# A change to a kernel

A Trainium2 kernel in Tile for eight cores. Each change is traced through the code before it is run; then its result is given, and at the end why.

## The reference

~~~python
import jax, jax.numpy as jnp
from jax import lax
import numpy as np
D_MODEL = 1024
BATCH = 1
SEQ = 512
DEPTH = 1
MIX_WIDTH = D_MODEL
CONV_WIDTH = MIX_WIDTH // 2
CONV_GROUPS = 8
CONV_K = 3
MLSTM_HEADS = 4
MLSTM_V_DIM = (MIX_WIDTH - CONV_WIDTH) // MLSTM_HEADS
MLSTM_QK_DIM = MLSTM_V_DIM // 2
CHUNK = 128
D_FF = 2816
FFN_RESIDUAL_SCALE = 0.5
EPS = 1e-6
NEG_INF = -1e30
IN_SIZES = (CONV_WIDTH, CONV_WIDTH, CONV_WIDTH,
            MLSTM_HEADS * MLSTM_QK_DIM, MLSTM_HEADS * MLSTM_QK_DIM,
            MLSTM_HEADS * MLSTM_V_DIM, MLSTM_HEADS * MLSTM_V_DIM,
            2 * MLSTM_HEADS, 2 * MLSTM_HEADS)
W_IN_COLS = sum(IN_SIZES)
kernel_name = "hybrid_conv_mlstm_macaron_sandwich_encoder"
def rmsnorm(x, g):
    x32 = x.astype(jnp.float32)
    y = x32 * lax.rsqrt(jnp.mean(x32 * x32, axis=-1, keepdims=True) + EPS)
    return (y * g.astype(jnp.float32)).astype(x.dtype)
def swiglu(x, w_in, w_out):
    gate, up = jnp.split(x @ w_in, 2, axis=-1)
    return (jax.nn.silu(gate) * up) @ w_out
def mlstm_chunkwise(q, k, v, li, lf):
    B, H, S, DK = q.shape
    DV = v.shape[-1]
    NC = S // CHUNK
    q = q.reshape(B, H, NC, CHUNK, DK)
    k = k.reshape(B, H, NC, CHUNK, DK)
    v = v.reshape(B, H, NC, CHUNK, DV)
    li = li.reshape(B, H, NC, CHUNK)
    lf = lf.reshape(B, H, NC, CHUNK)
    b = jnp.cumsum(lf, axis=-1)
    g = b[..., -1]
    causal = jnp.tril(jnp.ones((CHUNK, CHUNK), dtype=bool))
    D = jnp.where(causal, b[..., :, None] - b[..., None, :] + li[..., None, :], NEG_INF)
    m_intra = jnp.max(D, axis=-1)
    w = g[..., None] - b + li
    m_chunk = jnp.max(w, axis=-1)
    e = jnp.exp(w - m_chunk[..., None])
    C_chunk = jnp.einsum('bhcl,bhclk,bhclv->bhckv', e, k, v)
    n_chunk = jnp.einsum('bhcl,bhclk->bhck', e, k)
    def step(carry, inp):
        C, n, m = carry
        g_c, Cc, nc, mc = inp
        m_new = jnp.maximum(g_c + m, mc)
        a = jnp.exp(g_c + m - m_new)
        s = jnp.exp(mc - m_new)
        C_new = a[..., None, None] * C + s[..., None, None] * Cc
        n_new = a[..., None] * n + s[..., None] * nc
        return (C_new, n_new, m_new), (C, n, m)
    init = (jnp.zeros((B, H, DK, DV), jnp.float32),
            jnp.zeros((B, H, DK), jnp.float32),
            jnp.full((B, H), NEG_INF, jnp.float32))
    xs = (jnp.moveaxis(g, 2, 0), jnp.moveaxis(C_chunk, 2, 0),
          jnp.moveaxis(n_chunk, 2, 0), jnp.moveaxis(m_chunk, 2, 0))
    _, (C_prev, n_prev, m_prev) = lax.scan(step, init, xs)
    C_prev = jnp.moveaxis(C_prev, 0, 2)
    n_prev = jnp.moveaxis(n_prev, 0, 2)
    m_prev = jnp.moveaxis(m_prev, 0, 2)
    m_inter = b + m_prev[..., None]
    m_t = jnp.maximum(m_inter, m_intra)
    P = jnp.exp(D - m_t[..., None]) * jnp.einsum('bhctk,bhcsk->bhcts', q, k)
    inter = jnp.exp(m_inter - m_t)
    numer = inter[..., None] * jnp.einsum('bhctk,bhckv->bhctv', q, C_prev) \
        + jnp.einsum('bhcts,bhcsv->bhctv', P, v)
    denom = inter * jnp.einsum('bhctk,bhck->bhct', q, n_prev) + jnp.sum(P, axis=-1)
    h = numer / jnp.maximum(jnp.abs(denom), jnp.exp(-m_t))[..., None]
    return h.reshape(B, H, S, DV)
def mixer(xn, w_in, conv_w, conv_b, gate_i_bias, gate_f_bias, head_gain, w_out):
    Bsz, S, _ = xn.shape
    H, DK, DV = MLSTM_HEADS, MLSTM_QK_DIM, MLSTM_V_DIM
    split_points = [int(p) for p in np.cumsum(IN_SIZES)[:-1]]
    bg, cg, hc, q, k, v, o, ig, fg = jnp.split(xn @ w_in, split_points, axis=-1)
    u = cg * hc
    u = lax.conv_general_dilated(u, conv_w[:, None, :].astype(u.dtype), window_strides=(1,),
                                 padding=[(1, 1)], dimension_numbers=('NWC', 'WIO', 'NWC'),
                                 feature_group_count=CONV_WIDTH)
    y_conv = bg * (u + conv_b.astype(u.dtype))
    def heads(t, d):
        return t.reshape(Bsz, S, H, d).transpose(0, 2, 1, 3).astype(jnp.float32)
    qh = heads(q, DK) * (DK ** -0.5)
    kh = heads(k, DK)
    vh = heads(v, DV)
    li = (ig.astype(jnp.float32) + gate_i_bias.astype(jnp.float32)).reshape(Bsz, S, 2, H).transpose(2, 0, 3, 1)
    lf = jax.nn.log_sigmoid(fg.astype(jnp.float32) + gate_f_bias.astype(jnp.float32)).reshape(Bsz, S, 2, H).transpose(2, 0, 3, 1)
    h_fwd = mlstm_chunkwise(qh, kh, vh, li[0], lf[0])
    flip = lambda t: jnp.flip(t, axis=2)
    h_bwd = flip(mlstm_chunkwise(flip(qh), flip(kh), flip(vh), flip(li[1]), flip(lf[1])))
    h = h_fwd + h_bwd
    h = h * lax.rsqrt(jnp.mean(h * h, axis=-1, keepdims=True) + EPS) \
        * head_gain.astype(jnp.float32).reshape(H, 1, DV)
    h = h.transpose(0, 2, 1, 3).reshape(Bsz, S, H * DV).astype(xn.dtype)
    y_mlstm = jax.nn.sigmoid(o) * h
    return jnp.concatenate([y_conv, y_mlstm], axis=-1) @ w_out
def setup_float32(seed: int = 0) -> dict:
    key = jax.random.key(0)
    ks = jax.random.split(key, 20)
    H = MLSTM_HEADS
    def nrm(k, shape, scale):
        return jax.random.normal(k, shape, jnp.float32) * scale
    def gain(k, n):
        return 1.0 + 0.05 * jax.random.normal(k, (DEPTH, n), jnp.float32)
    f_bias = jnp.tile(jnp.linspace(3.0, 6.0, H, dtype=jnp.float32), 2)[None, :] + nrm(ks[12], (DEPTH, 2 * H), 0.1)
    return {
        'x': jax.random.normal(ks[0], (BATCH, SEQ, D_MODEL), jnp.float32),
        'norm_ffn1_pre': gain(ks[1], D_MODEL),
        'norm_ffn1_post': gain(ks[2], D_MODEL),
        'w_ffn1_in': nrm(ks[3], (DEPTH, D_MODEL, 2 * D_FF), D_MODEL ** -0.5),
        'w_ffn1_out': nrm(ks[4], (DEPTH, D_FF, D_MODEL), D_FF ** -0.5),
        'norm_mix_pre': gain(ks[5], D_MODEL),
        'norm_mix_post': gain(ks[6], D_MODEL),
        'w_mix_in': nrm(ks[7], (DEPTH, D_MODEL, W_IN_COLS), D_MODEL ** -0.5),
        'conv_w': nrm(ks[8], (DEPTH, CONV_K, CONV_WIDTH), CONV_K ** -0.5),
        'conv_b': nrm(ks[9], (DEPTH, CONV_WIDTH), 0.02),
        'gate_i_bias': nrm(ks[10], (DEPTH, 2 * H), 0.1),
        'gate_f_bias': f_bias,
        'mlstm_norm': gain(ks[11], H * MLSTM_V_DIM),
        'w_mix_out': nrm(ks[13], (DEPTH, MIX_WIDTH, D_MODEL), MIX_WIDTH ** -0.5),
        'norm_ffn2_pre': gain(ks[14], D_MODEL),
        'norm_ffn2_post': gain(ks[15], D_MODEL),
        'w_ffn2_in': nrm(ks[16], (DEPTH, D_MODEL, 2 * D_FF), D_MODEL ** -0.5),
        'w_ffn2_out': nrm(ks[17], (DEPTH, D_FF, D_MODEL), D_FF ** -0.5),
    }
def reference_float32(x, norm_ffn1_pre, norm_ffn1_post, w_ffn1_in, w_ffn1_out,
              norm_mix_pre, norm_mix_post, w_mix_in, conv_w, conv_b,
              gate_i_bias, gate_f_bias, mlstm_norm, w_mix_out,
              norm_ffn2_pre, norm_ffn2_post, w_ffn2_in, w_ffn2_out):
    for l in range(DEPTH):
        h = swiglu(rmsnorm(x, norm_ffn1_pre[l]), w_ffn1_in[l], w_ffn1_out[l])
        x = x + FFN_RESIDUAL_SCALE * rmsnorm(h, norm_ffn1_post[l])
        h = mixer(rmsnorm(x, norm_mix_pre[l]), w_mix_in[l], conv_w[l], conv_b[l],
                  gate_i_bias[l], gate_f_bias[l], mlstm_norm[l], w_mix_out[l])
        x = x + rmsnorm(h, norm_mix_post[l])
        h = swiglu(rmsnorm(x, norm_ffn2_pre[l]), w_ffn2_in[l], w_ffn2_out[l])
        x = x + FFN_RESIDUAL_SCALE * rmsnorm(h, norm_ffn2_post[l])
    return x
_drawn_inputs = setup_float32
def setup_float32(seed=0):
    import zlib
    import numpy as np
    out = dict(_drawn_inputs(seed))
    spreads = {}
    factors = {'conv_b': 4.499, 'gate_i_bias': 8.0, 'mlstm_norm': 3.206, 'norm_ffn2_post': 3.637}
    for name, (base, spread) in spreads.items():
        noise = np.random.default_rng([zlib.crc32(name.encode()), seed]).standard_normal(out[name].shape)
        drawn = base * np.exp(spread * noise) if base else spread * noise
        out[name] = __import__('jax').numpy.asarray(drawn.astype(out[name].dtype))
    for name, factor in factors.items():
        out[name] = (out[name] * factor).astype(out[name].dtype)
    return out
def setup_inputs():
    return {k: jnp.asarray(v).astype(jnp.bfloat16) for k, v in setup_float32(0).items()}
def reference(**inputs):
    out = reference_float32(**{k: v.astype(jnp.float32) for k, v in inputs.items()})
    return jax.tree.map(lambda v: v.astype(jnp.bfloat16), out)
~~~

## The kernel

This version passes the check below. Parts that the changes do not touch are left out, as marked.

~~~python
from contextlib import contextmanager
import concourse.bass as bass
from concourse import mybir
from concourse.masks import make_identity
BF = mybir.dt.bfloat16
F32 = mybir.dt.float32
I32 = mybir.dt.int32
ALU = mybir.AluOpType
ACT = mybir.ActivationFunctionType
ET = mybir.EngineType
AX = mybir.AxisListType
G8 = [list(range(8))]
EPS = 1e-6
D = 1024
FF = 352
MS = [128, 128, 96]
LNSET = "natural_log_exp_and_others"
SILUSET = "silu_and_others"
DOUBLE = {
    "hT", "sg", "gs", "ur", "pnsq", "pnl", "pnr", "pn_z", "pn_xg", "pn_zg", "rsq", "ur_c", "bg_c", "prsq", "prl", "prr", "pr_g", "pr_xn0", "pr_xn1", "E", "den", "hx", "hh", "hs", "hj",
    "hl", "hr", "yt", "xb", "xf0", "xf1", "cgs", "eo_", "fn_xs", "fn_l", "fn_ss", "fn_r",
}
def input_shard_spec():
    r = ("core_a", "core_b", "hbm")
    return {"w_ffn1_out": (None, r, None), "w_ffn2_out": (None, r, None)}
PARTS = [[(0, 4), (4, 4)], [(0, 4), (4, 2), (6, 2)]]
class K:
    def __init__(self, tc, ins, outs):
        self.tc, self.nc, self.ins, self.out = tc, tc.nc, ins, outs[0]
    def pt(self, tag, shape, dtype=F32):
        return self.psum.tile(shape, dtype, name=f"ps_{tag}", tag=tag, bufs=6 if tag == "big" else 2)
    def wt(self, name, shape, dtype=F32):
        return self.work.tile(shape, dtype, name=name, tag=name, bufs=2 if name in DOUBLE else 1)
    def ct(self, name, shape, dtype=F32):
        return self.const.tile(shape, dtype, name=name)
    def warm(self, n, tag="big", cols=512, one=False):
        for i in range(n):
            if not (one and i):
                p = self.pt(tag, [128, cols])
            self.nc.tensor.matmul(p[:], lhsT=self.onesb[:], rhs=self.wz[:, 0:cols], start=True, stop=True)
    def load_ffn_in(self, name, tile, ks):
        w = self.ins[name]
        for k in ks:
            for gu in range(2):
                src = w[0, 256 * k : 256 * (k + 1), bass.ds(self.pid * FF + gu * 2816, FF)]
                self.nc.sync.dma_start(out=tile[:, 2 * k : 2 * k + 2, gu, :], in_=src.rearrange("(k p) f -> p k f", p=128))
    def load_ffn_out(self, name, tile):
        nc, w = self.nc, self.ins[name]
        nc.sync.dma_start(out=tile[:, 0:2, :], in_=w[0, 0:256, :].rearrange("(k p) f -> p k f", p=128))
        nc.sync.dma_start(out=tile[0:96, 2, :], in_=w[0, 256:352, :])
    def ldx(self, c, hfs):
        for hf in hfs:
            r = 384 - 128 * c if hf else 128 * c
            self.nc.sync.dma_start(out=self.xt[c][hf][:], in_=self.ins["x"][0, r : r + 128, :])
    def load_x(self):
        self.xt = [[self.ct(f"xt{c}{hf}", [128, D], BF) for hf in range(2)] for c in range(2)]
        self.vg = self.ct("vg", [8, 128], BF)
        self.nc.scalar.dma_start(out=self.vg[:], in_=self.ins["norm_ffn1_pre"][0, :].rearrange("(f p) -> f p", p=128))
        self.ldx(0, (0, 1))
# ... lines 60 to 63 left out
        self.w1i = self.ct("w1i", [128, 8, 2, FF], BF)
        self.w1o = self.ct("w1o", [128, 3, D], BF)
# ... lines 66 to 87 left out
        def cols(dst, col, n):
            nc.sync.dma_start(out=dst, in_=wm[0, :, bass.ds(col, n)].rearrange("(k p) f -> p k f", p=128))
        self.wall = self.ct("wall", [128, 8, 260], BF)
        self.wo = self.ct("wo", [128, 8, 128], BF)
# ... lines 92 to 100 left out
    def loads_late(self):
        nc, h = self.nc, self.h
        nc.vector.memset(self.wo[:, :, 0:1], 0.0)
        nc.vector.memset(self.wmo[:, :, 0:1], 0.0)
        wm = self.ins["w_mix_in"]
        for dst, col in ((self.wo[:], h * 128 + 2560),):
            nc.sync.dma_start(out=dst, in_=wm[0, :, bass.ds(col, 128)].rearrange("(k p) f -> p k f", p=128))
        for j in range(2):
            nc.sync.dma_start(out=self.wmo[:, j, :], in_=self.ins["w_mix_out"][0, bass.ds(h * 128 + 512 * j, 128), :])
    def loads2(self):
        nc = self.nc
        nc.vector.memset(self.w1i[:, :, :, 0:1], 0.0)
        nc.vector.memset(self.w1o[:, :, 0:1], 0.0)
        self.load_ffn_in("w_ffn2_in", self.w1i, range(4))
        self.load_ffn_out("w_ffn2_out", self.w1o)
# ... lines 116 to 135 left out
    def setup_small(self):
# ... lines 137 to 142 left out
        nc.vector.tensor_copy(self.vec[:], pv[:])
        nc.vector.tensor_scalar(self.vec[:, 0:8], self.vec[:, 0:8], 0.5, None, ALU.mult)
        nc.vector.tensor_scalar(self.vec[:, 32:40], self.vec[:, 32:40], 0.5, None, ALU.mult)
        self.vec2 = self.ct("vec2", [128, 8], F32)
        nc.vector.tensor_tensor(self.vec2[:], self.vec[:, 16:24], self.vec[:, 24:32], ALU.mult)
# ... lines 148 to 154 left out
    def setup_mixer(self):
        nc = self.nc
        g = nc.gpsimd
        def sel(dst, src, pat, base, cm):
            g.affine_select(out=dst, in_=src, pattern=[[pat, 128]], compare_op=ALU.is_ge, fill=0.0, base=base, channel_multiplier=cm)
# ... lines 160 to 166 left out
        for n, src, st, b, cm in (("X", neg1, 1, 0, -1), ("O", self.onesb, -1, -1, 1), ("Y", neg1, 1, -127, 1)):
            t = self.rowm[n] = self.ct("rowm" + n, [128, 2, 128], BF)
            k = 1 if n == "O" else 0
            sel(t[:, k, :], src[:], st, b, cm)
            g.memset(t[:, 1 - k, :], 1.0 if n == "O" else -1.0)
        self.m32 = self.ct("m32", [128, 32], F32)
        m = self.ct("m32_", [128, 32], F32)
# ... lines 174 to 189 left out
    def setup_mixer2(self):
# ... lines 191 to 203 left out
        for i in range(3):
            nc.gpsimd.tensor_scalar(self.dg[:, i, :], self.identb[:], self.cw[:, i : i + 1], None, ALU.mult)
    def rsqrt_act(self, ss, name, n, shape):
        nc = self.nc
        l = self.wt(name + "l", shape)
        nc.scalar.activation(l[:], ss, ACT.Ln, bias=self.eps[:], scale=1.0 / n)
        r = self.wt(name + "r", shape)
        nc.scalar.activation(r[:], l[:], ACT.Exp, scale=-0.5)
        return r
    def g1(self):
        nc = self.nc
        pg = self.pt("small", [128, 8], BF)
        nc.tensor.transpose(pg[:], self.vg[:], self.identb[0:8, 0:8])
        self.g1c = self.ct("g1c", [128, 8], F32)
        nc.vector.tensor_copy(self.g1c[:], pg[:])
    def transposed(self, c, hfs, plan):
# ... lines 220 to 222 left out
        for hf in hfs:
            idm = self.revb if hf else self.identb
            for f0, n, eng in plan[hf]:
                pt = self.pt("big" if c == 0 else "small", [128, n, 128], BF)
                for f in range(n):
                    nc.tensor.transpose(pt[:, f, :], self.xt[c][hf][:, 128 * (f0 + f) : 128 * (f0 + f) + 128], idm[:])
                parts.append((hf, f0, n, pt, eng))
        for hf, f0, n, pt, eng in parts:
            if eng[0] == "v":
                k = n // len(eng)
                for i in range(0, n, k):
# ... lines 234 to 238 left out
                    )
            else:
                for f in range(n):
                    nc.scalar.activation(
                        x0n[:, f0 + f, 128 * hf : 128 * hf + 128], pt[:, f, :], ACT.Copy, scale=self.g1c[:, f0 + f : f0 + f + 1]
                    )
    def scale_rows(self, c, rs):
# ... lines 246 to 251 left out
        for hf in range(2):
            for i in range(2):
                nc.tensor.matmul(
                    pr[:, 128 * hf : 128 * hf + 128],
                    lhsT=hl[:, i, hf : hf + 1].broadcast_to([128, 128]),
                    rhs=(self.revb if hf else self.identb)[:],
                    start=i == 0,
                    stop=i == 1,
                )
        yield
        nc.vector.tensor_copy(self.rb[c][:], pr[:])
        yield
    def sums(self, c):
        nc = self.nc
        ss = self.wt("fn_ss", [128, 2])
        j = [self.wt(f"fn_j{hf}", [128, D], BF) for hf in range(2)]
        x0, x1 = self.xt[c]
        nc.scalar.activation(j[0][:], x0[:], ACT.Square, accum_out=ss[:, 0:1])
        if c:
            nc.scalar.activation(j[1][:], x1[:], ACT.Square, accum_out=ss[:, 1:2])
        else:
            nc.vector.tensor_tensor_reduce(
                out=j[1][:], in0=x1[:], in1=x1[:], scale=1.0, scalar=0.0, op0=ALU.mult, op1=ALU.add, accum_out=ss[:, 1:2]
            )
        return self.rsqrt_act(ss[:], "fn_", D, [128, 2])
    def glu(self, j, pg, pu, hT, rb):
        nc = self.nc
        m = MS[j]
        sg = self.wt("sg", [128, 256], F32)
        if rb is None:
            nc.scalar.activation(sg[0:m, :], pg[0:m, :], ACT.Silu)
            nc.vector.tensor_tensor(hT[0:m, j, :], pu[0:m, :], sg[0:m, :], ALU.mult)
        else:
            gs = self.wt("gs", [128, 256], F32)
            ur = self.wt("ur", [128, 256], F32)
            nc.vector.tensor_tensor(gs[0:m, :], pg[0:m, :], rb[0:m], ALU.mult)
            nc.scalar.activation(sg[0:m, :], gs[0:m, :], ACT.Silu)
            nc.vector.tensor_tensor(ur[0:m, :], pu[0:m, :], rb[0:m], ALU.mult)
            nc.vector.tensor_tensor(hT[0:m, j, :], ur[0:m, :], sg[0:m, :], ALU.mult)
    def ffn(self, c, xn, wi, wo, send, kouter=None, rha=False, evac="vsvs", rb=None, pre=0, first=None):
        nc = self.nc
        hT = self.wt("hT", [128, 3, 256], BF)
        if kouter is not None:
            ps = [[self.pt("big", [128, 256]) for _ in range(2)] for _ in range(3)]
            def mm(j, gu, k):
                m = MS[j]
                nc.tensor.matmul(
                    ps[j][gu][0:m, :], lhsT=wi[:, k, gu, 128 * j : 128 * j + m], rhs=xn(k), start=k == 0, stop=k == 7
                )
            for k in range(6):
                for j in range(3):
                    for gu in range(2):
                        mm(j, gu, k)
                if k > 2:
                    next(kouter)
            for j in range(3):
                for gu in range(2):
                    for k in (6, 7):
                        mm(j, gu, k)
            for j in range(3):
                self.glu(j, ps[j][0], ps[j][1], hT, rb)
            yield
        else:
            for j in range(3):
                m = MS[j]
                pg = self.pt("big", [128, 256])
                pu = self.pt("big", [128, 256])
                ks = [(gu, k) for gu in range(2) for k in range(8)]
                ends = (8,)
                if first and j == 0:
                    ks = [(gu, k) for k in range(8) for gu in range(2)]
                    ends = (2 * first,)
                for i, (gu, k) in enumerate(ks):
                    if i in ends:
                        yield
                    nc.tensor.matmul(
                        (pg, pu)[gu][0:m, :], lhsT=wi[:, k, gu, 128 * j : 128 * j + m], rhs=xn(k), start=k == 0, stop=k == 7
                    )
                if first and j == 0:
                    yield
                self.glu(j, pg, pu, hT, rb)
                yield
        def put(part, f, n, po, eng):
            f -= PARTS[c][part][0]
            if rha:
                src = po.rearrange("p e (s a) -> p e s a", a=32)
                dst = send[part][:, :, 2 * f : 2 * (f + n), :].rearrange("p s (e h) a -> p e s (h a)", h=2)
            else:
                src = po.rearrange("p e (h s a) -> p (e h) s a", h=2, a=16)
                dst = send[part][:, :, 2 * f : 2 * (f + n), :].rearrange("p s f a -> p f s a")
            if eng == "v":
                nc.vector.tensor_copy(dst, src)
            else:
                nc.scalar.copy(dst, src)
        def mms(po, f, step, js):
            for e in range(step):
                for j in js:
                    m = MS[j]
                    nc.tensor.matmul(
                        po[:, e, :],
                        lhsT=wo[0:m, j, 128 * (f + e) : 128 * (f + e) + 128],
                        rhs=hT[0:m, j, :],
                        start=e == 0 and j == 0,
                        stop=e == step - 1 and j == 2,
                    )
        early = []
        for f2 in range(pre):
            po = self.pt("big", [128, 2, 256])
            mms(po, 2 * f2, 2, (0, 1))
            early.append(po)
        for f2 in range(4):
            part = [i for i, (f, n) in enumerate(PARTS[c]) if f <= 2 * f2 < f + n][0]
            step = 1 if PARTS[c][part][0] == 6 else 2
            for f in range(2 * f2, 2 * f2 + 2, step):
                if f2 < pre:
                    po = early[f2]
                    mms(po, f, step, (2,))
                else:
                    po = self.pt("big", [128, step, 256])
                    mms(po, f, step, range(3))
                put(part, f, step, po[:], evac[f2] if step == 2 else "vs"[f % 2])
            yield
    @contextmanager
    def exchanges(self, dsts):
        with self.tc.collective(replica_groups=G8, shared_outs=dsts, sems=len(dsts)) as cc:
            self.cc, self.sems = cc, list(cc.sems)
            yield
    def exchange(self, parts, **pattern):
        for d, s in parts:
            sem = self.sems.pop(0)
            n = self.cc.remote_dma_broadcast_einops(d, s, remote_sem=sem, **pattern)
            self.cc.wait_inc(sem, n, acquire=[d])
    def a2a(self, recv, send, g=slice(None)):
        self.exchange(
            [(r[:], s[:].rearrange("p s f a -> p s (f a)")) for r, s in zip(recv[g], send[g])], rearrange="R P S F -> S P R F"
        )
    def reduce8(self, c, recv, parts=(0, 1, 2)):
        y = self.pt("small", [128, 8, 32])
        for i, ((f, n), part) in enumerate(zip(PARTS[c], recv)):
            for r in range(8 if i in parts else 0):
                self.nc.tensor.matmul(
                    y[:, f : f + n, :],
                    lhsT=self.identb[:],
                    rhs=part[:, r, :].rearrange("p (f a) -> p f a", a=32),
                    start=r == 0,
                    stop=r == 7,
                )
        return y
    def sum8(self, eng, part, y, name):
        n = part.shape[2]
        a = self.wt(name + "a", [128, 4, n])
        eng.tensor_tensor(a[:], part[:, 0:4, :], part[:, 4:8, :], ALU.add)
        eng.tensor_tensor(a[:, 0:2, :], a[:, 0:2, :], a[:, 2:4, :], ALU.add)
        eng.tensor_tensor(y, a[:, 0, :], a[:, 1, :], ALU.add)
    def reduce8v(self, c, recv):
        self.r8y = self.wt("r8y", [128, 8, 32])
        for (f, n), part in zip(PARTS[c], recv):
            self.sum8(self.nc.vector, part, self.r8y[:, f : f + n, :].rearrange("p f a -> p (f a)"), "r8")
            yield
    def reduce8p(self, c, recv):
        assert len(recv) == 2
        y0 = self.wt("r8z", [128, 4, 32])
        self.sum8(self.nc.gpsimd, recv[0], y0[:].rearrange("p f a -> p (f a)"), "r8")
        y = self.reduce8(c, recv, (1,))
        return y0, y
    def reduce4(self, c, recv):
        ys = [(slice(0, 4), self.pt("small", [128, 4, 32])), (slice(4, 8), self.pt("big", [128, 4, 32]))]
        for g in range(2):
            y = ys[g][1]
            for hf in range(2):
                for i in range(4):
                    self.nc.tensor.matmul(
                        y[:, :, 16 * hf : 16 * hf + 16],
                        lhsT=self.identb[:],
                        rhs=recv[g][:, 2 * i + hf, :].rearrange("p (f a) -> p f a", a=16),
                        start=i == 0,
                        stop=i == 3,
                    )
        return ys
    def vecb(self, i):
        return self.vec[:, 8 * i : 8 * i + 8].unsqueeze(2).broadcast_to([128, 8, 32])
    def featsum(self, sq):
        ss = self.pt("small", [128, 32])
        for f in range(8):
            self.nc.tensor.matmul(ss[:], lhsT=self.onesb[:], rhs=sq[:, f, :], start=f == 0, stop=f == 7)
        return ss
    def chain_rows(self, c, reduce, recv, gpost, gpre, dst, rows):
        nc = self.nc
        xT = self.xT[c]
        fused = gpost != 0
        if fused:
            xg = self.wt("pn_xg", [128, 8, 32])
            nc.vector.tensor_tensor(xg[:], xT[:], self.vecb(gpre), ALU.mult)
        y = reduce(c, recv)
        sq = self.wt("pnsq", [128, 8, 32], BF)
        z = self.wt("pn_z", [128, 8, 32])
        if isinstance(y, tuple):
            y0, y = y
            nc.gpsimd.tensor_tensor(sq[:, 0:4, :], y0[:], y0[:], ALU.mult)
            nc.gpsimd.tensor_tensor(z[:, 0:4, :], y0[:], self.vecb(gpost)[:, 0:4, :], ALU.mult)
            ys = [(slice(4, 8), y[:, 4:8, :])]
        else:
            ys = y if isinstance(y, list) else [(slice(0, 8), y)]
        for fs, y in ys:
            nc.scalar.activation(sq[:, fs, :], y[:], ACT.Square)
        if fused:
            zg = self.wt("pn_zg", [128, 8, 32])
            for fs, y in ys:
                nc.vector.tensor_tensor(zg[:, fs, :], y[:], self.vec2[:, fs].unsqueeze(2).broadcast_to([128, fs.stop - fs.start, 32]), ALU.mult)
        for fs, y in ys:
            nc.vector.tensor_tensor(z[:, fs, :], y[:], self.vecb(gpost)[:, fs, :], ALU.mult)
        yield
        ss = self.featsum(sq)
        r = self.rsqrt_act(ss[:], "pn", D, [128, 32])
        n = 8 // len(dst)
        xn = [self.wt(f"pr_xr{g}_{n}", [128, n, 32], BF) for g in range(len(dst))]
        x1 = self.xT[c] = self.ct(f"x1_{c}_{gpost}", [128, 8, 32])
        def make_x1():
            nc.vector.tensor_tensor(z[:], z[:], r[:].unsqueeze(1).broadcast_to([128, 8, 32]), ALU.mult)
            nc.vector.tensor_tensor(x1[:], z[:], xT[:], ALU.add)
        if not fused:
            make_x1()
        def scaled(g):
            fs = slice(n * g, n * g + n)
            nc.vector.tensor_tensor(zg[:, fs, :], zg[:, fs, :], r[:].unsqueeze(1).broadcast_to([128, n, 32]), ALU.mult)
        if fused:
            scaled(0)
        for g in range(len(dst)):
            fs = slice(n * g, n * g + n)
            if fused:
                if g + 1 < len(dst):
                    scaled(g + 1)
                nc.vector.tensor_tensor(xn[g][:], zg[:, fs, :], xg[:, fs, :], ALU.add)
            else:
                gv = self.vec[:, 8 * gpre + n * g : 8 * gpre + n * g + n].unsqueeze(2).broadcast_to([128, n, 32])
                nc.vector.tensor_tensor(xn[g][:], x1[:, fs, :], gv, ALU.mult)
        if fused:
            make_x1()
        elif c == 0:
            yield
        for g in range(len(dst)):
            if fused:
                self.exchange([(dst[g], xn[g][:].rearrange("p f a -> p (f a)"))], repeat="R P F -> S P R F")
            else:
                self.exchange([(dst[g], xn[g][:].rearrange("p f (h a) -> p (f h) a", a=16))], repeat="R P F a -> S P F (R a)")
            yield
        sq = self.wt("prsq", [128, 8, 32], BF)
        nc.scalar.activation(sq[:], x1[:], ACT.Square)
        yield
        ss = self.featsum(sq)
        r = self.rsqrt_act(ss[:], "pr", D, [128, 32])
        self.exchange([(rows[:], r[:])], repeat="R P F -> S P R F")
        yield
    def chain(self, c, reduce, recv, gpost, gpre, rsqrt, dst, last=False):
        nc = self.nc
        y = reduce(c, recv)
        ys = y if isinstance(y, list) else [(slice(0, 8), y)]
        sq = self.wt("pnsq", [128, 8, 32], BF)
        z = self.wt("pn_z", [128, 8, 32])
        for fs, y in ys:
            nc.scalar.activation(sq[:, fs, :], y[:], ACT.Square)
        for fs, y in ys:
            nc.vector.tensor_tensor(z[:, fs, :], y[:], self.vecb(gpost)[:, fs, :], ALU.mult)
        yield
        ss = self.featsum(sq)
        r = rsqrt(ss[:], "pn", D, [128, 32])
        rb = r[:].unsqueeze(1).broadcast_to([128, 8, 32])
        nc.vector.tensor_tensor(z[:], z[:], rb, ALU.mult)
        if last:
            xb = self.wt("xb", [128, 8, 32], BF)
            nc.vector.tensor_tensor(xb[:, :, 0:16], z[:, :, 0:16], self.xT[c][:, :, 0:16], ALU.add)
            nc.vector.tensor_tensor(xb[:, :, 16:32][:, :, ::-1], z[:, :, 16:32], self.xT[c][:, :, 16:32], ALU.add)
            yield
            pf = self.pt("small", [32, 8, 128], BF)
            for f in range(8):
                nc.tensor.transpose(pf[:, f, :], xb[:, f, :], self.identb[:])
            xf = [self.wt(f"xf{g}", [32, 512], BF) for g in range(2)]
            nc.vector.tensor_copy(xf[0][:], pf[:, 0:4, :].rearrange("p f c -> p (f c)"))
            nc.scalar.copy(xf[1][:], pf[:, 4:8, :].rearrange("p f c -> p (f c)"))
            out = self.out
            self.exchange([(dst[g][:], xf[g][:]) for g in range(2)], repeat="R P F -> S P R F")
            for g in range(2):
                o = out[0, 128 * c : 128 * c + 128, 512 * g : 512 * g + 512].rearrange("(r a) d -> a r d", a=16)
                nc.sync.dma_start(out=o, in_=dst[g][0:16, :, :])
                o = out[0, 384 - 128 * c : 512 - 128 * c, 512 * g : 512 * g + 512].rearrange("(r a) d -> a r d", a=16)
                nc.sync.dma_start(out=o[:, ::-1, :], in_=dst[g][16:32, :, :])
            yield
            return
        x1 = self.ct(f"x1_{c}_{gpost}", [128, 8, 32])
        nc.vector.tensor_tensor(x1[:], z[:], self.xT[c][:], ALU.add)
        self.xT[c] = x1
        yield
        sq = self.wt("prsq", [128, 8, 32], BF)
        nc.scalar.activation(sq[:], x1[:], ACT.Square)
        xg = self.wt("pr_g", [128, 8, 32])
        nc.vector.tensor_tensor(xg[:], x1[:], self.vecb(gpre), ALU.mult)
        yield
        ss = self.featsum(sq)
        r = rsqrt(ss[:], "pr", D, [128, 32])
        xn = [self.wt(f"pr_xn{g}", [128, 4, 32], BF) for g in range(2)]
        for g in range(2):
            nc.vector.tensor_tensor(
                xn[g][:], xg[:, 4 * g : 4 * g + 4, :], r[:].unsqueeze(1).broadcast_to([128, 4, 32]), ALU.mult
            )
        yield
        self.exchange([(dst[g], xn[g][:].rearrange("p f a -> p (f a)")) for g in range(2)], repeat="R P F -> S P R F")
        yield
    def last_x(self):
        nc = self.nc
        x = self.pt("small", [128, 256], BF)
        for f in range(8):
            nc.tensor.transpose(x[32 * (f // 2) : 32 * (f // 2) + 32, 128 * (f % 2) : 128 * (f % 2) + 128], self.xb1[:, f, :], self.identb[:])
        self.lx = self.wt("la_x", [128, 256])
        nc.vector.tensor_copy(self.lx[:], x[:])
    def last(self, c, recv, gpost, dst, whole):
        nc = self.nc
        self.warm(3)
        ys = [(slice(f, f + n), self.pt("big", [128, n, 32])) for f, n in PARTS[c]]
        sq = self.wt("pnsq", [128, 8, 32], BF)
        yg = self.wt("la_y", [128, 8, 32], BF)
        gv = self.vecb(gpost)
        for (fs, y), part in zip(ys, recv):
            for r in range(8):
                nc.tensor.matmul(
                    y[:],
                    lhsT=self.identb[:],
                    rhs=part[:, r, :].rearrange("p (f a) -> p f a", a=32),
                    start=r == 0,
                    stop=r == 7,
                )
        for fs, y in ys:
            nc.scalar.activation(sq[:, fs, :], y[:], ACT.Square)
        for fs, y in ys:
            nc.vector.tensor_tensor(yg[:, fs, 0:16], y[:, :, 0:16], gv[:, fs, 0:16], ALU.mult)
            nc.vector.tensor_tensor(yg[:, fs, 16:32][:, :, ::-1], y[:, :, 16:32], gv[:, fs, 16:32], ALU.mult)
        ss = self.featsum(sq)
        sc = self.wt("la_s", [128, 1])
        j = self.wt("la_j", [128, 32])
        nc.vector.tensor_tensor_reduce(out=j[:], in0=ss[:], in1=self.m32[:], scale=1.0, scalar=0.0, op0=ALU.mult, op1=ALU.add, accum_out=sc[:])
        r = self.rsqrt_act(sc[:], "la", D, [128, 1])
        t = self.pt("small", [128, 256], BF)
        for f in range(8):
# ... lines 594 to 597 left out
        for q in range(2):
            cs = slice(512 * q, 512 * q + 512)
            o = self.out[0, 128 * c : 128 * c + 128, cs].rearrange("(r a) d -> a r d", a=16)
            nc.sync.dma_start(out=o, in_=whole[q][0:16, :, :])
            o = self.out[0, 384 - 128 * c : 512 - 128 * c, cs].rearrange("(r a) d -> a r d", a=16)
            nc.sync.dma_start(out=o[:, ::-1, :], in_=whole[q][16:32, :, :])
    def own(self, c, k):
        return self.xm[c][k // 4][:, bass.ds(self.half + 2 * (k % 4), 1), :].rearrange("p h t -> p (h t)")
    def oth(self, c, k):
        return self.xm[c][k // 4][:, bass.ds(2 * (k % 4) + 1 - self.half, 1), :].rearrange("p h t -> p (h t)")
    def rows(self, c, half, ps=slice(None)):
        return self.rw[c][ps, :, bass.ds(half * 16, 16)]
    def mx_vkq(self, c):
# ... lines 611 to 624 left out
        half = self.pidv % 2
        s3 = lambda t: t.rearrange("p (r a) -> p r a", a=16)
        rc = self.rc[c] = self.ct(f"rc{c}", [128, 2])
        dj = self.wt("dj", [128, 128])
# ... lines 629 to 634 left out
        yield
        nc.vector.tensor_tensor(s3(self.kT[:, c, :]), s3(p[64:128, :]), self.rows(c, half, slice(64, 128)), ALU.mult)
        nc.vector.scalar_tensor_tensor(s3(self.qT[:, c, :]), s3(p[0:64, :]), 0.125, self.rows(c, half, slice(0, 64)), ALU.mult, ALU.mult)
        yield
        nc.scalar.activation(self.v1[:, 2 + c, 0:128], po[:, 64:192], ACT.Copy, scale=rc[:, 1:2])
        nc.scalar.activation(self.v1[:, c, 0:128], pv[:, 0:128], ACT.Copy, scale=rc[:, 0:1])
        nc.scalar.activation(self.kO[:, c, :], po[:, 0:64], ACT.Copy, scale=rc[:, 1:2])
        nc.gpsimd.tensor_scalar(self.nrc[:, c : c + 1], rc[:, 0:1], -1.0, None, ALU.mult)
        yield
    def mx_conv_mm(self, c):
        nc = self.nc
        n = 129 if c else 128
        half = self.pidp % 2
        rsq = self.wt("rsq", [128, 129])
        s3 = lambda t: t.rearrange("p (r a) -> p r a", a=16)
        nc.gpsimd.tensor_tensor(s3(rsq[:, 0:128]), self.rows(c, half), self.rows(c, half), ALU.mult)
        if c:
            o = self.rw[c][:, 7, bass.ds(31 - 16 * half, 1)]
            nc.gpsimd.tensor_tensor(rsq[:, 128:129], o, o, ALU.mult)
        pa = self.pt("big", [128, 129])
        cgs = self.wt("cgs", [128, 129])
        for j in (1, 2, 0):
            if j == 2:
                pb = self.pt("big", [128, 129] if c else [128, 258])
            if j == 0:
                pz = self.pt("big", [128, 128])[:] if c else pb[:, 130:258]
            p = pa if j == 1 else pb if j == 2 else pz
            for k in range(8):
                nc.tensor.matmul(p[:, 0:128], lhsT=self.wconv[:, k, j, :], rhs=self.own(c, k), start=k == 0, stop=k == 7)
# ... lines 664 to 679 left out
    def mx_conv_taps(self):
        pcv = self.pt("small", [128, 256])
        for i in range(3):
            self.nc.tensor.matmul(pcv[:], lhsT=self.dg[:, i, :], rhs=self.u[:, i : i + 256], start=i == 0, stop=i == 2)
        def evac(t):
            self.nc.vector.scalar_tensor_tensor(
                self.ycT[:, t, :], pcv[:, 128 * t : 128 * t + 128], self.vec[:, 43:44], self.bgs[:, t, :], ALU.add, ALU.mult
            )
        return evac
# ... lines 689 to 701 left out
    def mixer_alloc(self):
        self.Gt = self.ct("Gt", [128, 4, 4])
        self.rw = [self.ct(f"rw{c}", [128, 8, 32]) for c in range(2)]
        self.rc = [None, None]
        self.nrc = self.ct("nrc", [128, 2])
        self.kO = self.ct("kO", [128, 2, 64])
        self.kT = self.ct("kT", [64, 2, 128], BF)
        self.qT = self.ct("qT", [64, 2, 128], BF)
        self.bgs = self.ct("bgs", [128, 2, 128])
        self.ycT = self.ct("ycT", [128, 2, 128], BF)
        self.so = self.ct("so", [128, 2, 128])
        self.ymT = self.ct("ymT", [128, 2, 128], BF)
    def mixer(self, send):
# ... lines 715 to 717 left out
        for _ in range(7):
# ... lines 719 to 743 left out
        def col(t, *ix):
            return t[(slice(None),) + ix].broadcast_to([128, 128])
        def row_i(blocks, d, idm):
            r = self.pt("big", [128, 256])
            for i, b in enumerate(blocks):
                for hl in range(2):
                    nc.tensor.matmul(
                        r[:, 128 * i : 128 * i + 128], lhsT=col(ih, hl, b, slice(d, d + 1)), rhs=idm[:], start=i + hl == 0, stop=False
                    )
            return r
        def row_f(r, n, g, k1, c1, c2):
            m = self.rowm[n]
            for hl in range(2):
                nc.tensor.matmul(
                    r[:, 128 * k1 : 128 * k1 + 128], lhsT=col(lh, hl, g, slice(c1, c1 + 1)), rhs=m[:, 1 if n == "O" else 0, :], start=False, stop=False
                )
            for hl in range(2):
                nc.tensor.matmul(
                    r[:], lhsT=col(lh, hl, g, slice(c2, c2 + 1)), rhs=m[:].rearrange("p k t -> p (k t)"), start=False, stop=hl == 1
                )
# ... lines 764 to 768 left out
        B = self.pt("small", [128, 3, 2])
# ... lines 770 to 782 left out
        MX = self.wt("MX", [128, 256])
        MY = self.wt("MY", [128, 256])
# ... lines 785 to 796 left out
        def expb(e, src, bias):
            nc.scalar.activation(e, src, ACT.Exp, bias=bias, scale=-1.0)
        EX = self.wt("EX", [128, 3, 128])
        EY = self.wt("EY", [128, 3, 128])
# ... lines 801 to 805 left out
        SX = self.wt("SX", [128, 2, 128])
        SY = self.wt("SY", [128, 2, 128])
# ... lines 808 to 822 left out
        PX = self.wt("PX", [128, 3, 128], BF)
        PY = self.wt("PY", [128, 3, 128], BF)
        def pmul(P, E, S, off):
            nc.vector.scalar_tensor_tensor(P[:, 0:3:2, :], E[:, 0:3:2, :], 1.0, S[:], ALU.min, ALU.mult)
            nc.vector.scalar_tensor_tensor(P[:, 1, :], E[:, 1, :], 1.0, off, ALU.min, ALU.mult)
# ... lines 828 to 840 left out
        C = self.pt("small", [64, 130])
# ... lines 842 to 866 left out
        T = range(2)
# ... lines 868 to 901 left out
        py = [None, None]
        pos = []
        for t in T:
            nc.vector.scalar_tensor_tensor(yt[t][:], hh[t][:], hr[t][:], self.so[:, t, :], ALU.mult, ALU.mult)
            for g in range(2):
                po = self.pt("big", [128, 4, 128])
                for e in range(4):
                    f = 4 * (e // 2) + 2 * g + e % 2
                    nc.tensor.matmul(po[:, e, :], lhsT=self.wmo[:, 0, 128 * f : 128 * f + 128], rhs=self.ycT[:, t, :], start=e == 0, stop=False)
                pos.append(po)
            if t == 0:
# ... lines 913 to 916 left out
        for t in T:
            nc.vector.tensor_scalar(self.ymT[:, t, :], py[t][:], self.vec[:, 44:45], None, ALU.mult)
        for t in T:
            for b in range(2):
                for e in range(4):
                    f = 4 * (e // 2) + 2 * b + e % 2
                    nc.tensor.matmul(pos[2 * t + b][:, e, :], lhsT=self.wmo[:, 1, 128 * f : 128 * f + 128], rhs=self.ymT[:, t, :], start=False, stop=e == 3)
            for g in range(2):
                dst = send[t][g][:].rearrange("p s f a -> p f s a")
                src = [pos[2 * t + b][:, 2 * g : 2 * g + 2, :].rearrange("p e (s a) -> p e s a", a=16) for b in range(2)]
                nc.vector.tensor_copy(dst[:, 0:2], src[0])
                nc.scalar.copy(dst[:, 2:4], src[1])
            self.a2a(self.rm[t], send[t])
            self.warm(1, "small")
    def run(self):
        tc, nc = self.tc, self.nc
        with tc.sbuf_pool(name="const", bufs=1) as self.const, tc.sbuf_pool(name="work", bufs=1) as self.work, tc.psum_pool(
            name="psum", bufs=1
        ) as self.psum, tc.manual_schedule(engines={ET.PE, ET.Activation, ET.DVE, ET.Pool, ET.SP}):
            self.body()
    def body(self):
# ... lines 938 to 940 left out
        self.h = self.pid // 2
        self.pidp = nc.gpsimd.partition_id()
        nc.scalar.preload_act_table_set(LNSET)
        self.consts()
        self.loads()
        self.x0n = [self.ct(f"x0n{c}", [128, 8, 256], BF) for c in range(2)]
        self.xm = [[self.ct(f"xm{c}{g}", [128, 8, 128], BF) for g in range(2)] for c in range(2)]
        send = [[self.ct(f"s{c}{f}", [128, 8, 2 * n, 16], BF) for f, n in PARTS[c]] for c in range(2)]
        recv = [[self.ct(f"r{c}{f}", [128, 8, 32 * n], BF) for f, n in PARTS[c]] for c in range(2)]
        sm = [[self.ct(f"sm{c}{g}", [128, 8, 4, 16], BF) for g in range(2)] for c in range(2)]
# ... lines 951 to 954 left out
        ]
        finw = [[self.ct(f"fin{c}{g}", [32, 8, 512], BF) for g in range(2)] for c in range(2)]
        fin = [finw[0], [finw[1][q // 2][:, :, 256 * (q % 2) : 256 * (q % 2) + 256] for q in range(4)]]
        self.mixer_alloc()
        def drain(g):
            for _ in g:
                pass
        def steps(g, n):
            for _ in range(n):
                next(g)
        rb2 = self.ct("rb2", [128, 8, 32])
        everything = lambda *ts: [t for x in ts for t in (everything(*x) if isinstance(x, list) else [x[:]])]
        with self.exchanges(everything(recv, self.xm, self.rw)):
            self.warm(4)
            self.warm(1, cols=256)
            self.g1()
            self.rb = [self.ct(f"rb{c}", [128, 256], F32) for c in range(2)]
            self.transposed(0, (0, 1), [[(0, 4, "v"), (4, 4, "s")], [(0, 2, "v"), (2, 2, "s"), (4, 4, "v")]])
            rs0 = self.sums(0)
            def between():
# ... lines 975 to 986 left out
                yield
            f0 = self.ffn(0, lambda k: self.x0n[0][:, k, :], self.w1i, self.w1o, send[0], between(), rb=self.rb[0])
            f = self.ffn(1, lambda k: self.x0n[1][:, k, :], self.w1i, self.w1o, send[1], evac="vsss", rb=self.rb[1], pre=1)
            next(f0)
            self.setup_mixer()
            steps(f, 1)
            next(self.sr1)
            next(self.sr1)
            steps(f, 3)
            drain(f0)
            self.a2a(recv[0], send[0])
            self.setup_small()
            self.loads_late()
            ch = self.chain_rows(0, self.reduce8p, recv[0], 0, 1, [d[:] for d in self.xm[0]], self.rw[0])
            steps(f, 2)
            nc.scalar.preload_act_table_set(LNSET)
            next(ch)
            steps(f, 1)
            next(ch)
            steps(f, 1)
            self.a2a(recv[1], send[1], slice(0, 1))
            steps(f, 1)
            self.a2a(recv[1], send[1], slice(1, 2))
            steps(f, 1)
            self.a2a(recv[1], send[1], slice(2, 3))
            next(ch)
            next(ch)
            self.setup_mixer2()
            next(ch)
            p0 = self.mx_vkq(0)
            self.warm(1)
            next(ch)
            self.warm(3)
            ch = self.chain_rows(1, self.reduce8, recv[1], 0, 1, [d[:] for d in self.xm[1]], self.rw[1])
            next(ch)
            steps(p0, 2)
            next(ch)
            steps(p0, 4)
            next(ch)
            next(ch)
            cm = self.mx_conv_mm(0)
            next(cm)
            next(ch)
            next(p0)
            steps(cm, 2)
            po0 = self.mx_o(0)
            next(po0)
            drain(p0)
            drain(cm)
            drain(po0)
        with self.exchanges(everything(self.rm, x2, rb2, recv, fin)):
            self.mixer(sm)
            c0 = self.chain_rows(0, self.reduce4, self.rm[0], 2, 3, x2[0], rb2)
            c1 = self.chain(1, self.reduce4, self.rm[1], 2, 3, self.rsqrt_act, x2[1])
            self.warm(4)
            next(c0)
            self.warm(1)
            next(c0)
            next(c1)
            self.warm(3, one=True)
            steps(c0, 3)
            next(c1)
            self.warm(2, one=True)
            next(c0)
            def xk(c):
                n = 8 // len(x2[c])
                return lambda k: x2[c][k // n][:, :, 32 * (k % n) : 32 * (k % n) + 32]
            f0 = self.ffn(0, xk(0), self.w1i, self.w1o, send[0], rha=True, rb=rb2[:].rearrange("p r a -> p (r a)"), first=2)
            f = self.ffn(1, xk(1), self.w1i, self.w1o, send[1], rha=True, evac="vsss", pre=2)
            steps(f0, 1)
            next(c0)
            next(c1)
            steps(f0, 1)
            next(c1)
            next(c1)
            self.xb1 = self.ct("xb1", [128, 8, 32], BF)
            nc.gpsimd.tensor_copy(self.xb1[:, :, 0:16], self.xT[1][:, :, 0:16])
            nc.gpsimd.tensor_copy(self.xb1[:, :, 16:32][:, :, ::-1], self.xT[1][:, :, 16:32])
            nc.scalar.preload_act_table_set(SILUSET)
            steps(f0, 5)
            steps(f, 1)
            drain(f0)
            self.a2a(recv[0], send[0])
            red = self.reduce8v(0, recv[0])
            ch = self.chain(0, lambda *_: self.r8y, recv[0], 4, None, self.rsqrt_act, fin[0], last=True)
            steps(f, 1)
            self.last_x()
            next(red)
            steps(f, 2)
            next(red)
            steps(f, 2)
            nc.scalar.preload_act_table_set(LNSET)
            next(ch)
            steps(f, 1)
            next(ch)
            steps(f, 1)
            self.a2a(recv[1], send[1], slice(0, 1))
            steps(f, 1)
            self.a2a(recv[1], send[1], slice(1, 2))
            steps(f, 1)
            self.a2a(recv[1], send[1], slice(2, 3))
            next(ch)
            self.last(1, recv[1], 4, fin[1], finw[1])
def kernel(tc, ins, outs):
    K(tc, ins, outs).run()
~~~

## The check

Each version is built for the chip and then run in the instruction-level simulator with its race detector on. The run must end, and the outputs must be finite and agree with the reference within bounds. A version can fail by a data race, a semaphore race, a deadlock, NaN or inf, wrong values, a read of memory that it has not written, or a refusal by the build. The simulator fills memory that was never written with NaN and refuses most reads of bytes that still belong to an earlier tile. Tile gives a tile its slot at its first write; tiles of one tag take their slots in the order in which the code first writes them, while other ready work may be reordered; a deadlock over slots is found when the kernel is built.

## Change 1, to the kernel above

~~~diff
--- before.py
+++ after.py
@@ -288,7 +288,7 @@
             nc.scalar.activation(sg[0:m, :], gs[0:m, :], ACT.Silu)
             nc.vector.tensor_tensor(ur[0:m, :], pu[0:m, :], rb[0:m], ALU.mult)
             nc.vector.tensor_tensor(hT[0:m, j, :], ur[0:m, :], sg[0:m, :], ALU.mult)
-    def ffn(self, c, xn, wi, wo, send, kouter=None, rha=False, evac="vsvs", rb=None, pre=0, first=None):
+    def ffn(self, c, xn, wi, wo, send, kouter=None, rha=False, evac="vsvs", rb=None, pre=0, first=None, mid=False):
         nc = self.nc
         hT = self.wt("hT", [128, 3, 256], BF)
         if kouter is not None:
@@ -359,6 +359,8 @@
             po = self.pt("big", [128, 2, 256])
             mms(po, 2 * f2, 2, (0, 1))
             early.append(po)
+        if mid:
+            yield
         for f2 in range(4):
             part = [i for i, (f, n) in enumerate(PARTS[c]) if f <= 2 * f2 < f + n][0]
             step = 1 if PARTS[c][part][0] == 6 else 2
@@ -403,10 +405,14 @@
         eng.tensor_tensor(a[:], part[:, 0:4, :], part[:, 4:8, :], ALU.add)
         eng.tensor_tensor(a[:, 0:2, :], a[:, 0:2, :], a[:, 2:4, :], ALU.add)
         eng.tensor_tensor(y, a[:, 0, :], a[:, 1, :], ALU.add)
-    def reduce8v(self, c, recv):
-        self.r8y = self.wt("r8y", [128, 8, 32])
+    def reduce8v(self, c, recv, gpost):
+        y = self.wt("r8y", [128, 8, 32])
+        self.r8 = sq, z = self.wt("pnsq", [128, 8, 32], BF), self.wt("pn_z", [128, 8, 32])
         for (f, n), part in zip(PARTS[c], recv):
-            self.sum8(self.nc.vector, part, self.r8y[:, f : f + n, :].rearrange("p f a -> p (f a)"), "r8")
+            fs = slice(f, f + n)
+            self.sum8(self.nc.vector, part, y[:, fs, :].rearrange("p f a -> p (f a)"), "r8")
+            self.nc.gpsimd.tensor_tensor(sq[:, fs, :], y[:, fs, :], y[:, fs, :], ALU.mult)
+            self.nc.gpsimd.tensor_tensor(z[:, fs, :], y[:, fs, :], self.vecb(gpost)[:, fs, :], ALU.mult)
             yield
     def reduce8p(self, c, recv):
         assert len(recv) == 2
@@ -504,14 +510,17 @@
         yield
     def chain(self, c, reduce, recv, gpost, gpre, rsqrt, dst, last=False):
         nc = self.nc
-        y = reduce(c, recv)
-        ys = y if isinstance(y, list) else [(slice(0, 8), y)]
-        sq = self.wt("pnsq", [128, 8, 32], BF)
-        z = self.wt("pn_z", [128, 8, 32])
-        for fs, y in ys:
-            nc.scalar.activation(sq[:, fs, :], y[:], ACT.Square)
-        for fs, y in ys:
-            nc.vector.tensor_tensor(z[:, fs, :], y[:], self.vecb(gpost)[:, fs, :], ALU.mult)
+        if last:
+            sq, z = self.r8
+        else:
+            y = reduce(c, recv)
+            ys = y if isinstance(y, list) else [(slice(0, 8), y)]
+            sq = self.wt("pnsq", [128, 8, 32], BF)
+            z = self.wt("pn_z", [128, 8, 32])
+            for fs, y in ys:
+                nc.scalar.activation(sq[:, fs, :], y[:], ACT.Square)
+            for fs, y in ys:
+                nc.vector.tensor_tensor(z[:, fs, :], y[:], self.vecb(gpost)[:, fs, :], ALU.mult)
         yield
         ss = self.featsum(sq)
         r = rsqrt(ss[:], "pn", D, [128, 32])
@@ -1052,7 +1061,7 @@
                 n = 8 // len(x2[c])
                 return lambda k: x2[c][k // n][:, :, 32 * (k % n) : 32 * (k % n) + 32]
             f0 = self.ffn(0, xk(0), self.w1i, self.w1o, send[0], rha=True, rb=rb2[:].rearrange("p r a -> p (r a)"), first=2)
-            f = self.ffn(1, xk(1), self.w1i, self.w1o, send[1], rha=True, evac="vsss", pre=2)
+            f = self.ffn(1, xk(1), self.w1i, self.w1o, send[1], rha=True, evac="vsss", pre=2, mid=True)
             steps(f0, 1)
             next(c0)
             next(c1)
@@ -1067,8 +1076,8 @@
             steps(f, 1)
             drain(f0)
             self.a2a(recv[0], send[0])
-            red = self.reduce8v(0, recv[0])
-            ch = self.chain(0, lambda *_: self.r8y, recv[0], 4, None, self.rsqrt_act, fin[0], last=True)
+            red = self.reduce8v(0, recv[0], 4)
+            ch = self.chain(0, None, recv[0], 4, None, self.rsqrt_act, fin[0], last=True)
             steps(f, 1)
             self.last_x()
             next(red)
~~~

### Trace

1. The hunks in order, without judgement.
 - `ffn` gains `mid=False`. No buffer is touched.
 - `ffn` gains `if mid: yield` between the `pre` loop and the `for f2 in range(4)` loop. It adds one stopping point.
 - `reduce8v` takes `gpost`. It allocates `r8y`, `pnsq` (BF) and `pn_z` (F32), stores the last two as `self.r8`, and after each `sum8` adds two GpSimd `tensor_tensor` instructions per part.
 - `chain` takes `sq, z = self.r8` when `last`. Otherwise it keeps the old block. The ACT Squares and DVE multiplies of the last chain go.
 - The second block's `f` passes `mid=True`.
 - The `red` and `ch` calls pass `4` and `None`.

2. Names and order in `reduce8v`. `self.r8 = sq, z = a, b` binds the tuple to `self.r8` and unpacks it. Is `self.r8` set before `chain` reads it? The generator body of `red` starts at the first `next(red)`. The first `next(ch)` comes after two `next(red)`. `PARTS[0]` is `[(0,4),(4,4)]`, so two trips write `sq` and `z` for features 0..3 and 4..7: all 8 features. The chain's `featsum(sq)` and its multiply of `z` therefore read written bytes, and `reduce=None` is never called when `last` is true.

3. Operands of the new GpSimd instructions. `y` is an SBUF work tile, `sq` and `z` are SBUF tiles, and `vecb` views `self.vec` in SBUF, written by the `tensor_copy` of `setup_small`. No PSUM operand appears, which is what the Trainium skill's PSUM page forbids to GpSimd. Shapes are `[128,4,32]` throughout. The same formula with `vecb(gpost)[:, 0:4, :]` on GpSimd already stands in `chain_rows`. The write of `y` by DVE and the read by GpSimd are on tracked tiles, so Tile emits the wait.

4. Slots. `pnsq` and `pn_z` are in `DOUBLE`, two slots each. In the second block they are first written by `c0`, then `c1`, then `red`, then (`pnsq` only) `last`. The third write takes the slot of `c0`. `c0`'s last read of `pnsq` is its `featsum`, and of `pn_z` its `make_x1`, both issued long before `red`. `last` takes `c1`'s `pnsq` slot, read by `c1`'s featsum earlier. `r8y` and `r8a` keep one slot, and their readers precede any new writer. This closes, with no slot cycle.

5. The removed block. It held the Squares on ACT and the multiplies on DVE, reading `self.r8y`. The waits that went with them are per-tile ones, and the new writers of `sq` and `z` carry their own. Nothing else reads `self.r8y` in the printed lines.

6. The extra `yield`: count the stops of `f` (c=1, `first=None`, `kouter=None`). Each j stops at `i == 8` and after `glu`, so 2 × 3 = 6 stops. Before the change the f2 loop added 4, giving 10. With `mid=True` there is one more, giving 11: stops 1 to 6 for the glu part, 7 for `pre` alone, 8 for f2=0, 9 for f2=1, 10 for f2=2, 11 for f2=3.

7. Does the caller take the eleventh step? List the advances in the second block: `steps(f, 1)` before `drain(f0)` gives 1; `steps(f, 1)` before `last_x` gives 2; `steps(f, 2)` gives 4; `steps(f, 2)` gives 6; after the first `next(ch)`, `steps(f, 1)` gives 7; after the second `next(ch)`, 8; then `a2a(... slice(0, 1))`; 9; `slice(1, 2)`; 10; `slice(2, 3)`. After that come `next(ch)` and `self.last(...)`. No `drain(f)` follows, and the diff has no hunk past the `red` lines: both final hunks move line numbers by the same 9. The total is ten, as in the passing code, and one short of eleven.

8. Check the old alignment. Old step 7 did `pre` and f2=0, and step 8 did f2=1. `PARTS[1]` is `[(0,4),(4,2),(6,2)]`, so part 0 (features 0..3) was full at its `a2a`. Step 9 did f2=2, features 4,5, part 1. Step 10 did f2=3, features 6 and 7, part 2. The count of ten was exact.

9. New alignment, by hand.
 - Step 7 issues the two early matmul groups and stops.
 - Step 8 does f2=0: `put(0, 0, 2, ...)` fills half of `send[1][0]` (slots 0..3 of 8 in its third dimension). `a2a` of part 0 goes out with features 2 and 3 not yet put.
 - Step 9 does f2=1 and writes features 2,3 after the exchange was issued. `a2a` of part 1 sends `send[1][1]` with nothing put in this block.
 - Step 10 does f2=2 and writes `send[1][1]`. `a2a` of part 2 sends `send[1][2]`.
 - f2=3 is never issued.

10. What do those unwritten bytes hold? `send` is made once in `body` with `self.ct`, pool `const`. The first block's ffn filled all of `send[1]`: its `f` has no `mid`, has 10 stops, and gets steps 1+3+2+1+1+1+1 = 10. So the bytes are written, finite and of the same tile. This makes neither NaN nor a never-written read. They are ffn1's partial products.

11. Could the late writes of steps 9 and 10 fail first as a race? They are DVE or ACT writes to `send[1][0]` and `send[1][1]` while a remote DMA may still read them. Tile tracks accesses to those tiles and orders the write after the read, as when the second block rewrites a buffer sent in the first. That leaves order intact and the values stale.

12. Does anything hang? Each `a2a` still runs once, popping its own semaphore, and all cores execute the same code. The two early `big` PSUM tiles are evacuated at steps 8 and 9, so `last`'s `warm(3)` and its three tiles find slots among six. Nothing waits on f2=3.

13. Effect. `last(1, recv[1], 4, ...)` sums `recv[1]` over 8 ranks. Features 2 to 7 of each core's eight partial blocks come from ffn1, only 0 and 1 from ffn2. These feed the sum of squares in `rsqrt_act` and then the output rows 128..384. The post gain carries a factor near 3.6 × 0.5, so the error is of the size of the output itself. `last` is partly left out, but nothing in it can restore the missing features.

14. Weighing. The GpSimd work in `reduce8v` closes on every point. The extra stop, unmatched by an extra advance, is certain on every schedule and yields finite, stale partial sums. The forecast is wrong values, with a race over the late writes a remote second.

Verdict before the run: it gives wrong values (chance of passing: 3 in 100).

### Result

The version gave wrong values.

~~~text
AssertionError: relative error 6.669601e-01 > 2e-2
assert 0.6669600822379986 < 0.02
~~~

## Trying a fix

Steps 7 and 9 found this fault: `f` has eleven stops and gets ten advances, so `last` sums stale features, matching relative error 6.669601e-01 against 2e-2. One more advance must precede `a2a(recv[1], send[1], slice(0, 1))`; after the second `next(ch)`, it keeps `mid` useful.

~~~diff
--- before.py
+++ after.py
@@ -1089,5 +1089,5 @@
             steps(f, 1)
             next(ch)
-            steps(f, 1)
+            steps(f, 2)
             self.a2a(recv[1], send[1], slice(0, 1))
             steps(f, 1)
~~~

The advances now total eleven. Stops 8 and 9 fill part 0 before its exchange, stop 10 fills part 1 and stop 11 part 2. The chain's `featsum` now stands between the early matmuls and f2=0; it uses the `small` tag, so the order of the `big` tiles is unchanged, and only two of six are held. The GpSimd products in `reduce8v` could still hide a second fault, but their operands and slots close. A pass is likely. Chance of passing: 92 in 100.

The patched version passed the check.

The run confirms that the eleventh advance suffices; the patched version was not run on a chip. It cures the fault, with every put of a part again ahead of its exchange, and keeps the whole change. That the last chain's `featsum` no longer comes after `f2=0` is the work of the change's extra stop, not of the patch. An extra advance between the two `next(ch)` lines would instead put `f2=0` back ahead of `featsum` and leave the extra stop without that effect; no run tested that.

## Why change 1 failed

The deciding rule comes from the code: an instruction behind a `yield` is emitted only when the generator is advanced. Before the change the counts matched exactly, and that match, with the advances placed ahead of each exchange, put each part's writes ahead of its `a2a`. A push delivers its count also when its source holds stale data that is written and finite, and `acquire=[d]` names the receive buffer, not the source. The emitted program itself sends stale data, so a chip would be harmed too (not run).

The trace in hindsight. The forecast was right. Steps 6 and 7 decided it by the counts, and step 9 followed each exchange by hand; all three hold. Step 11's doubt, a race over the late writes to `send[1][0]` and `send[1][1]`, did not come first: the message reports values. Step 12 expected no hang, and the failing run reached its comparison. Step 13 leaned on `last`, partly left out, and the result agrees. The GpSimd work of steps 2 to 5 also stands in the patched version, which passed with it.

To carry over. When a `yield` is added to a generator that the caller advances by fixed counts, recount stops against advances and check which writes now fall behind each `a2a`; a reused send buffer hides the missing writes as finite stale data.
